# A change to a kernel

A Trainium2 kernel in raw Bass. Each change is traced through the code before it is run; then its result is given, and at the end why.

## The inputs

From the reference program:

~~~python
D_MODEL = 1024
BATCH = 1
SEQ = 256
DEPTH = 1
SSD_INNER = D_MODEL
SSD_HEAD_DIM = 64
SSD_HEADS = SSD_INNER // SSD_HEAD_DIM
SSD_GROUPS = 4
SSD_STATE = 128
SSD_CHUNK = 128
SSD_CONV = 4
SSD_BC = SSD_GROUPS * SSD_STATE
SSD_CONV_CH = SSD_INNER + 2 * SSD_BC
DT_MIN = 0.001
DT_MAX = 0.1
ATT_HEAD_DIM = 64
ATT_HEADS = D_MODEL // 128
ATT_INNER = ATT_HEADS * ATT_HEAD_DIM
Q_BLOCK = 128
N_GROUPS = 4
EXPERTS_PER_GROUP = 4
N_EXPERTS = N_GROUPS * EXPERTS_PER_GROUP
TOP_K = 2
EXPERT_FF = D_MODEL // 2
IN_SIZES = (SSD_INNER, SSD_CONV_CH, SSD_HEADS, ATT_INNER, ATT_INNER, ATT_INNER, ATT_HEADS, D_MODEL, D_MODEL)
N_IN = sum(IN_SIZES)
N_MOD = 6
DEEPNORM_ALPHA = (2 * DEPTH) ** 0.25
DEEPNORM_BETA = (8 * DEPTH) ** -0.25
LN_EPS = 1e-5
DEPTH_2 = 2
HEAD_DIM = 64
ROPE_THETA = 10000.0
NORM_EPS = 1e-6
QUERY_BLOCK = 128
N_MEM = 256
SWA_HEADS = 8
SWA_KV_HEADS = 2
SWA_WINDOW = 128
NSA_HEADS = 8
NSA_KV_GROUPS = 2
NSA_CMP_BLOCK = 32
NSA_CMP_STRIDE = 16
NSA_SEL_BLOCK = 64
def setup_inputs(seed=0):
    out = dict(first_inputs(seed))
    for name, value in second_inputs(seed + 1).items():
        if name != "x":
            out[name + "_2"] = value
    return out
def setup_inputs(seed=0):
    import zlib
    import numpy as np
    out = dict(_drawn_inputs(seed))
    spreads = {}
    factors = {'b_mod': 3.553,
     'conv_b': 5.441,
     'd_skip': 3.688,
     'ssd_norm_w': 4.55,
     'b_router_group': 6.046,
     'b_router_expert': 8.0,
     'swa_sinks_2': 3.651,
     'nsa_pe_k_2': 8.0,
     'mla_q_norm_2': 3.851,
     'norm_xattn_2': 3.464}
    for name, (base, spread) in spreads.items():
        noise = np.random.default_rng([zlib.crc32(name.encode()), seed]).standard_normal(out[name].shape)
        drawn = base * np.exp(spread * noise) if base else spread * noise
        out[name] = jnp.asarray(drawn.astype(out[name].dtype))
    for name, factor in factors.items():
        out[name] = (out[name] * factor).astype(out[name].dtype)
    return out
~~~

## The kernel

This version passes the check below. Parts that the changes do not touch are left out, as marked.

~~~python
from contextlib import ExitStack
import numpy as np
import concourse.bass as bass
from concourse import mybir
F32 = mybir.dt.float32
F32R = mybir.dt.float32r
I32 = mybir.dt.int32
ALU = mybir.AluOpType
ACT = mybir.ActivationFunctionType
AX_X = mybir.AxisListType.X
P = 128
SEQ = 256
TB = SEQ // P
D = 1024
KD = D // P
HALF = 512
# ... lines 17 to 36 left out
HEADS, HD = 8, 64
# ... lines 38 to 40 left out
MLA_Q, MLA_KV, MLA_QK, MLA_ROPE = 384, 256, 96, 32
XH, XD = 4, 128
# ... lines 43 to 54 left out
    def __init__(self, ap, full, free, given=0):
        self.ap, self.full, self.free, self.given = ap, full, free, given
# ... lines 57 to 59 left out
    def turn(self, name, rnd=0):
# ... lines 61 to 68 left out
    def nth(self, part, name, rnd=0):
        return self.start[part] + rnd * self.per[part] + self.uses[part].index(name) + 1
class Steps:
    def __init__(self, eng, sem):
        self.eng, self.sem, self.base, self.n, self.rnd, self.per = eng, sem, 0, 0, 0, 0
    def begin(self, rnd, per):
        self.n, self.rnd, self.per = 0, rnd, per
# ... lines 76 to 80 left out
    def end(self, rounds=1):
        assert rounds == 1 or self.n == self.per, (self.n, self.per)
        self.base += rounds * self.n
        self.n, self.rnd, self.per = 0, 0, 0
class Named:
    def __init__(self, sem, **parts):
        self.sem, self.parts, self.start, total = sem, {}, {}, 0
        for part, (rounds, names) in parts.items():
            self.parts[part], self.start[part] = names, total
            total += rounds * len(names)
        self.total = total
    def at(self, part, name, rnd=0):
# ... lines 93 to 99 stand in the diff
PAIR_CHUNKS = ["gate0", "up0", "gate1", "up1", "down0", "down1"]
GATE_CHUNKS = [f"g{i}" for i in range(6)]
LAYER_CHUNKS = ([f"in{i}" for i in IN_ORDER] + ["g0", "qb", "kvb", "g1", "g2", "cmp", "g3", "g4", "g5"]
                + ["bra", "brb", "brc", "memk", "out0", "out1", "memv", "xq", "xo"]
                + [f"gu{i}" for i in range(KFF // 2)] + [f"fd{i}" for i in range(6)])
FOX_STEPS = [("fox", pp, qb) for pp in range(2) for qb in range(TB)]
SWA_STEPS = [("swa", pp, qb) for pp in range(2) for qb in range(TB)]
CMP_STEPS = [("cmp", 0, qb) for qb in range(TB)]
SEL_STEPS = [("sel", pp, qb) for pp in range(2) for qb in range(TB)]
WIN_STEPS = [("win", pp, qb) for pp in range(2) for qb in range(TB)]
MLA_STEPS = [("mla", pp, qb) for pp in range(2) for qb in range(TB)]
X_STEPS = [("x", 0, qb) for qb in range(TB)]
# ... lines 112 to 114 left out
SPLIT_X = [f"{tag}{i}" for tag, n in (("mix", 4), ("oa", 2), ("ob", 2), ("oc", 2), ("mem", 4), ("mg", 4), ("hx", 4), ("ox", 2), ("hf", 4)) for i in range(n)]
# ... lines 116 to 131 left out
def place_chunks():
    place, at, landed = {}, 0, [0] * SLOTS
    for part, (rounds, names) in PARTS.items():
        per = [0] * SLOTS
        for j, name in enumerate(names):
            per[(at + j) % SLOTS] += 16 * PIECES.get(name, 1) * (name != "unused")
        seen = [0] * SLOTS
        for j, name in enumerate(names):
# ... lines 140 to 148 left out
def two_blocks(nc, t, out):
    with ExitStack() as ctx, nc.allow_non_contiguous_dma(reason="small vectors turned onto partitions"):
        def sb(name, shape, dt=F32):
            return ctx.enter_context(nc.sbuf_tensor(name, shape, dt))
        def sem(name):
            return ctx.enter_context(nc.semaphore(name))
# ... lines 155 to 157 left out
        h_rows = sb("h_rows", [P, TB, D])
# ... lines 159 to 161 left out
        tri = sb("tri", [P, SEQ])
# ... lines 163 to 174 left out
        c_col = sb("c_col", [P, KD])
        c_act = sb("c_act", [P, KD])
# ... lines 177 to 223 left out
        at = 0
        mod = view(at, 6, D)
# ... lines 226 to 245 left out
        BIAS_ROW = P - (len(MOD_CHUNKS) - len(MOD_FIRST)) * (HALF // P)
# ... lines 247 to 271 left out
        xdt = h_rows[:, :, :].rearrange("p t (h d) -> p t h d", d=SSD_P)
        PW = C_G
        at = 0
# ... lines 275 to 310 left out
        at = S_AT + 3072
        o_tmp = view(at, 4, HD)
        at += 256
        kv_rows = h_rows
        mem_rows = h_rows
# ... lines 316 to 322 left out
        high_w = {name: (early_places if name.startswith("in") else late_places)[i % 2] for i, name in enumerate(SPLIT)}
        mix_high, mix_low = view_r("mix_high", LAT_AT, KD, SEQ), view_r("mix_low", LAT_AT + KD * SEQ, KD, SEQ)
        ROT_AT, KT_AT = QT_AT - 2816, QT_AT + 2048
        o_low = {"a": view_r("oa_low", LAT_AT - 1024, KF, SEQ), "b": view_r("ob_low", SLOT, KF, SEQ), "c": view_r("oc_low", ROT_AT, KF, SEQ)}
        o_high = {"a": view_r("oa_high", ROT_AT + 1024, KF, SEQ), "b": view_r("ob_high", KT_AT, KF, SEQ), "c": view_r("oc_high", KT_AT + 1024, KF, SEQ)}
        o_low["x"], o_high["x"] = o_low["a"], o_high["a"]
        mg_high, mem_high, hf_high = (view_r(name, v, KD, SEQ) for name, v in (("mg_high", ROT_AT), ("mem_high", KT_AT + 3072), ("hf_high", QT_AT)))
        hx_high, mem_low, h_low = mem_high, view_r("mem_low", S_AT, KD, SEQ), h_t_r
        ff_high, ff_low = view_r("ff_high", KT_AT, KFF, SEQ), view_r("ff_low", TB * PW, KFF, SEQ)
        def bank(name, first, n):
            ap = ctx.enter_context(nc.psum_tensor(f"ps_{name}", [P, n * HALF], F32))
            return Bank(ap, sem(f"{name}_full"), sem(f"{name}_free"))
        G0, G1 = bank("g0", 0, 1), bank("g1", 1, 1)
        S, PT = bank("s", 2, 2), bank("p", 4, 2)
# ... lines 337 to 343 stand in the diff
            return G[i // 2 if i < len(MOD_FIRST) else i % 2]
        def mod_cols(i):
            return mod[:, i // 2, i % 2 * HALF:(i % 2 + 1) * HALF]
        def banks_of(part, tag):
            return (S, PT) if part == "layer" and tag in ASIDE else G
        M0, M1, MO, MX = (Bank(b.ap, sem(f"expert_{n}_full"), sem(f"expert_{n}_free"), given)
                          for n, b, given in (("g0", G0, 2), ("g1", G1, 1), ("o", O, 1), ("x", X, 1)))
        EXPERT_BANKS = (M0, M1, MO, MX)
        landed = [sem(f"landed{s}") for s in range(SLOTS)]
        in_x, in_small, in_ln, in_stage, in_route = (sem(n) for n in ("in_x", "in_small", "in_ln", "in_stage", "in_route"))
        in_c, in_vec = sem("in_c"), sem("in_vec")
        consts = sem("consts")
        stored = sem("stored")
        c_tanh, c_ready = sem("c_tanh"), sem("c_ready")
# ... lines 358 to 364 left out
        high_ready = Named(sem("high_ready"), layer=(LAYERS, SPLIT))
        low_ready = Named(sem("low_ready"), layer=(LAYERS, SPLIT))
        x_high = Named(sem("x_high"), layer=(LAYERS, SPLIT_X))
        ff_high_ready, ff_low_ready = sem("ff_high_ready"), sem("ff_low_ready")
        gate_tanhed, ff_used = sem("gate_tanhed"), sem("ff_used")
        picked_ready, rounds_ready, sums_cleared = sem("picked_ready"), sem("rounds_ready"), sem("sums_cleared")
        expert_landed = [sem(f"expert_landed_{name}") for name in PAIR_CHUNKS]
        expert_used = sem("expert_used")
        pick_ready, pick_g_ready = sem("pick_ready"), sem("pick_g_ready")
        expert_tanhed, expert_steps = sem("expert_tanhed"), sem("expert_steps")
        z_tanhed = sem("z_tanhed")
        norms = ["mix", "qn", "kvn", "mem", "xattn", "ffn"]
        x_ready = Named(sem("x_ready"), mid=(1, ["x"]), layer=(LAYERS, ["ffn"]))
        squares = Named(sem("squares"), first=(1, ["gy"]), layer=(LAYERS, norms), last=(1, ["out"]))
# ... lines 379 to 385 stand in the diff
        in_layer, in_mem = sem("in_layer"), sem("in_mem")
        mod_parts = sem("mod_parts")
        g_col_ready, last_used = sem("g_col_ready"), sem("last_used")
        bg_tanhed, cmp_tanhed = sem("bg_tanhed"), sem("cmp_tanhed")
        cmp_exp = sem("cmp_exp")
        last_rows, out_ready = sem("last_rows"), sem("out_ready")
        dve_steps, act_steps, pool_steps = sem("vector_steps"), sem("scalar_steps"), sem("gpsimd_steps")
        used = {}
        def chunk(eng, part, name, rnd=0):
            slot, count, per = PLACE[part, name]
            eng.wait_ge(landed[slot], count + rnd * per)
            return ring[:, slot, :]
# ... lines 398 to 401 left out
        def _(pe):
            def claim(b, name, rnd=0):
                v = b.turn(name, rnd)
                if not (isinstance(v, int) and v == 0):
                    pe.wait_ge(b.free, v)
            def begin(part):
                per = LAYER_USES if part == "layer" else {}
                for n, b in BANKS.items():
                    b.begin(part, per.get(n, 0))
            def end(rounds=1):
                for n, b in BANKS.items():
                    b.end(rounds)
            def turned(part, tag, n, rnd=0):
# ... lines 415 to 422 stand in the diff
                        for tb in range(TB):
                            ins = pe.transpose(b.ap[0:size, i * SEQ + tb * P:i * SEQ + (tb + 1) * P], piece(tb), ident[:, :])
                    ins.then_inc(b.full, 1)
            def weights(part, name, k, n, rnd=0):
                if part == "layer" and name in SPLIT:
                    return split_chunk(name, k, n, rnd)
                return keys(chunk(pe, part, name, rnd), k, n)
            def split_chunk(name, k, n, rnd):
                pe.wait_ge(low_ready.sem, low_ready.at("layer", name, rnd))
                return keys(high_w[name], k, n), keys(ring_r[:, PLACE["layer", name][0], :], k, n)
            def passes(lhs, rhs):
                return [(lhs[0], rhs[0]), (lhs[0], rhs[1]), (lhs[1], rhs[0])] if isinstance(lhs, tuple) else [(lhs, rhs)]
            def product_rows(part, name, tag, lhs, w, nk, lo, n, rnd=0, last=True, blocks=range(TB)):
                for tb in blocks:
# ... lines 437 to 439 left out
                    for k in range(nk):
                        for i, (x, a) in enumerate(both):
# ... lines 442 to 446 left out
            def product_turned(part, name, tag, rhs, w, nk, rnd=0):
                for f in range(4):
# ... lines 449 to 451 left out
                    for k in range(nk):
                        both = passes(w, rhs)
                        for i, (a, x) in enumerate(both):
# ... lines 455 to 499 left out
                    for b in range(kbs):
                        ins = pe.matmul(O.ap[:, i * width:(i + 1) * width], probs_t[:, i, b, :], v(step, i, b),
                                        start=b == 0, stop=b == kbs - 1)
                ins.then_inc(O.full, 1)
            def attention(part, steps, q, kk, v, rnd=0, width=HD, filler=None):
                for step in steps[:2]:
                    score_step(part, step, q, kk(step), rnd)
                for n, step in enumerate(steps):
                    if filler and step in FILLERS:
                        filler(FILLERS[step])
                    turn_probs(part, step, rnd)
                    if n + 2 < len(steps):
# ... lines 512 to 517 stand in the diff
                if i in MOD_SUMMED:
                    pe.wait_ge(mod_parts, MOD_SUMMED.index(i) + 1)
                    claim(b, name)
                    pe.matmul(b.ap[:, 0:HALF], tri[:, P:SEQ], mod_cols(i), start=True, stop=False)
                    used["first", name] = (mod_parts, lambda rnd: MOD_SUMMED.index(i) + 1)
                else:
                    w = keys(chunk(pe, "first", name), KD, HALF)
                    claim(b, name)
                    for k in range(KD):
# ... lines 527 to 533 stand in the diff
                    ins = pe.matmul(b.ap[:, 0:HALF], tri[0:1, P:SEQ], b_mod[0:1, 0, i * HALF:(i + 1) * HALF], start=False, stop=True)
                else:
                    for j in range(HALF // P):
                        row = BIAS_ROW + (i - len(MOD_FIRST)) * (HALF // P) + j
                        ins = pe.matmul(b.ap[:, j * P:(j + 1) * P], ident[BIAS_ROW:, row:row + 1].broadcast_to([P - BIAS_ROW, P]), stage[BIAS_ROW:, :],
                                        start=False, stop=j == HALF // P - 1)
                ins.then_inc(b.full, 1)
            for i in MOD_ORDER:
                modulation(i)
# ... lines 543 to 550 stand in the diff
            for name in ["xbc0", "xbc1", "xbc2", "xbc3", "q", "k"]:
                product_turned("first", name, name, h_t, keys(chunk(pe, "first", name), KD, HALF), KD)
            for name, i in (("v", None), ("z0", 8), ("z1", 9), ("ga0", 10), ("ga1", 11)):
                product_rows("first", name, name, h_t, keys(chunk(pe, "first", name), KD, HALF), KD, 0, HALF)
                if i:
                    modulation(i)
            def gate_half(name, tb):
                product_rows("first", name, name, h_t, keys(chunk(pe, "first", name), KD, HALF), KD, 0, HALF, last=tb == 1, blocks=(tb,))
            for b in G:
                pe.wait_ge(b.free, b.nth("first", "v"))
            pe.wait_ge(forget_ready, 1)
            attention("first", FOX_STEPS, q_t, lambda s: k_t, lambda s, i, b: v_rows[
                :, b, (2 * (2 * s[1] + i % 2) + i // 2) * HD:(2 * (2 * s[1] + i % 2) + i // 2 + 1) * HD], filler=lambda half: gate_half(*half))
            pe.wait_ge(O.free, O.nth("first", step_tag(FOX_STEPS[-1])))
            turn_rows("fox", [lambda tb, k=k: fox_o[:, tb, k * P:(k + 1) * P] for k in range(KF)])
# ... lines 566 to 623 left out
            pe.wait_ge(rows.sem, rows.at("first", "gy"))
            turn_rows("gy", [lambda tb, k=k: ssd_y[:, tb, k * P:(k + 1) * P] for k in range(KD)])
            turned("first", "gy", 4)
# ... lines 627 to 629 left out
            pe.wait_ge(rows.sem, rows.at("first", "mg"))
            turn_rows("mg", [lambda tb, k=k: gate_att[:, tb, k * P:(k + 1) * P] for k in range(KD)])
            turned("first", "mg", 4)
# ... lines 633 to 636 left out
            pe.wait_ge(rows.sem, rows.at("first", "h2"))
            turn_rows("h2", [lambda tb, k=k: h_rows[:, tb, k * P:(k + 1) * P] for k in range(KD)])
            turned("first", "h2", 4)
# ... lines 640 to 651 left out
            def gather(q, name="taken"):
                pe.wait_ge(pick_ready, q + 1)
                for j, b in enumerate((MO, MX)):
                    claim(b, name, q - 1)
                    for i in range(4):
                        k = 4 * j + i
                        for tb in range(TB):
                            ins = pe.matmul(b.ap[:, i * P:(i + 1) * P], h_rows[:, tb, k * P:(k + 1) * P], pick[:, tb, :],
                                            start=tb == 0, stop=tb == TB - 1)
                    ins.then_inc(b.full, 1)
            def scatter(start=False, stop=False):
                for tb, b in enumerate((S, PT)):
# ... lines 664 to 684 left out
            with pe.Fori(0, n_pairs) as q:
# ... lines 686 to 690 left out
                for e, b in enumerate((M0, M1)):
# ... lines 692 to 711 left out
                for e, b in enumerate((M0, M1)):
                    wd = keys(pair_weights(4 + e), KF, D)
                    pe.wait_ge(b.free, b.nth("moe", f"hidden{e}", q))
                    lanes = slice(e * SLOT_TOKENS, (e + 1) * SLOT_TOKENS)
                    for half, y in enumerate((MO, MX)):
# ... lines 717 to 731 left out
            with pe.Fori(0, LAYERS) as l:
# ... lines 733 to 735 left out
                pe.wait_ge(rows.sem, rows.at("layer", "mix", l))
                turn_rows("mix", [lambda tb, k=k: h_rows[:, tb, k * P:(k + 1) * P] for k in range(KD)], l)
# ... lines 738 to 744 left out
                pe.wait_ge(rows.sem, rows.at("layer", "lat", l))
                turn_rows("lat", [lambda tb, k=k: lat[:, tb, k * P:(k + 1) * P] for k in range(5)], l)
# ... lines 747 to 756 left out
                pe.wait_ge(rows.sem, rows.at("layer", "twice", l))
                turn_rows("nsc", [pair(kc_twice, 0, i) for i in range(4)], l)
                pe.wait_ge(rows.sem, rows.at("layer", "swa", l))
                turn_rows("swa", [pair(swa_r, 0, i) for i in range(4)] + [lambda tb: swa_r[:, tb, 512:640]], l)
# ... lines 761 to 763 left out
                pe.wait_ge(rows.sem, rows.at("layer", "nsa", l))
                turn_rows("nsr", [pair(proj, C_BQ, i) for i in range(4)], l)
                turn_rows("nsq", [pair(nsa_q, 0, i) for i in range(4)]
# ... lines 767 to 770 left out
                pe.wait_ge(rows.sem, rows.at("layer", "blk", l))
# ... lines 772 to 778 left out
                pe.wait_ge(rows.sem, rows.at("layer", "hcv", l))
# ... lines 780 to 809 left out
                pe.wait_ge(rows.sem, rows.at("layer", "mk", l))
                turn_rows("mq", [lambda tb, h=h: mla_q[:, tb, h * MLA_QK:(h + 1) * MLA_QK] for h in range(HEADS)], l, MLA_QK)
                turn_rows("mk", [lambda tb, h=h: mla_k[:, tb, h * MLA_QK:(h + 1) * MLA_QK] for h in range(HEADS)], l, MLA_QK)
                turned("layer", "mk", 4, l)
                attention("layer", MLA_STEPS, qt, lambda s: kt, lambda s, i, b: kv_rows[:, b, (4 * s[1] + i) * P + HD:(4 * s[1] + i + 1) * P], l)
                for name, src in (("a", o_a), ("b", o_b), ("c", o_c)):
                    if name == "b":
                        pe.wait_ge(rows.sem, rows.at("layer", "ob", l))
                    else:
                        pe.wait_ge(O.free, O.nth("layer", step_tag((SWA_STEPS if name == "a" else MLA_STEPS)[-1]), l))
                    turn_rows(f"o{name}", [lambda tb, k=k, s=src: s[:, tb, k * P:(k + 1) * P] for k in range(KF)], l)
                for name in "abc":
                    if name == "c":
                        pe.wait_ge(rows.sem, rows.at("layer", "mem", l))
                        turn_rows("mem", [lambda tb, k=k: mem_rows[:, tb, k * P:(k + 1) * P] for k in range(KD)], l)
# ... lines 825 to 827 left out
                pe.wait_ge(rows.sem, rows.at("layer", "merged", l))
                turn_rows("mg", [lambda tb, k=k: merged[:, tb, k * P:(k + 1) * P] for k in range(KD)], l)
                turned("layer", "mg", 4, l)
# ... lines 831 to 833 left out
                pe.wait_ge(rows.sem, rows.at("layer", "xattn", l))
                turn_rows("hx", [lambda tb, k=k: h_rows[:, tb, k * P:(k + 1) * P] for k in range(KD)], l)
# ... lines 836 to 841 left out
                turn_rows("ox", [lambda tb, k=k: o_a[:, tb, k * P:(k + 1) * P] for k in range(KF)], l)
                turned("layer", "ox", 2, l)
                product_wide("layer", "xo", (o_high["x"], o_low["x"]), l)
                pe.wait_ge(rows.sem, rows.at("layer", "ffn", l))
                turn_rows("hf", [lambda tb, k=k: h_rows[:, tb, k * P:(k + 1) * P] for k in range(KD)], l)
# ... lines 847 to 851 left out
                for c in range(6):
                    w = split_chunk(f"fd{c}", KF if c < 5 else KFF - 20, D, l)
                    for k in range(4 * c, min(4 * c + 4, KFF)):
                        if k % 2 == 0:
                            pe.wait_ge(ff_low_ready, l * (KFF // 2) + k // 2 + 1)
                        for tb, b in enumerate((S, PT)):
                            for half in range(2):
                                for i, (a, x) in enumerate(passes((ff_high, ff_low), w)):
# ... lines 860 to 870 left out
        def _(sync):
            last = [None] * SLOTS
            def sources(part, name, rnd):
                def cols(w, lo, n):
                    return w.rearrange("(k p) n -> p k n", p=P)[:, :, lo:lo + n]
                if part == "first":
                    if name.startswith("mod"):
                        return [t["w_mod"][0].rearrange("(p k) n -> p k n", p=P)[:, :, int(name[3:]) * HALF:(int(name[3:]) + 1) * HALF]]
                    if name == "dtf":
                        return [cols(t["w_in"][0], OFF_DT, SSD_HEADS), cols(t["w_in"][0], OFF_F, FOX_HEADS)]
                    if name == "att":
                        return [cols(t["w_att_o"][0], 0, D)]
# ... lines 883 to 885 left out
                    return [cols(t[w][0], off + i * HALF, HALF)]
                i = int(name[-1]) if name[-1].isdigit() else 0
                if name.startswith("in"):
                    return [cols(t["w_in_2"][rnd], IN_AT[i], IN_AT[i + 1] - IN_AT[i])]
                if name.startswith("gu"):
                    i = int(name[2:])
                    return [cols(t["w_gate_up_2"][rnd], i * SEQ, SEQ), cols(t["w_gate_up_2"][rnd], D_FF + i * SEQ, SEQ)]
                if name.startswith("g"):
                    return [cols(t["w_in_2"][rnd], C_G + i * HALF, HALF)]
                if name == "cmp":
                    return [t[w][rnd].rearrange("(j p) n -> p j n", p=P) for w in ("nsa_wk1_2", "nsa_wv1_2")]
                if name.startswith("fd"):
                    return [cols(t["w_down_2"][rnd][i * HALF:min((i + 1) * HALF, D_FF), :], 0, D)]
# ... lines 899 to 902 left out
                return [cols(t[w][rnd], lo, n)]
            PAIRED = ("in0", "in2")
            def load(part, name, rnd=0):
# ... lines 906 to 912 left out
                pieces = sources(part, name, rnd)
# ... lines 914 to 916 left out
                elif part == "layer" and name in PAIRED:
                    dst = ring[:, slot, :].rearrange("p (k r f d) -> p k f r d", k=KD, f=2, d=HD)
                    src = pieces[0].rearrange("p k (f r d) -> p k f r d", f=2, d=HD)
                    dsts, pieces = ([v[:, k, f] for k in range(KD) for f in range(2)] for v in (dst, src))
                else:
                    n = sum(s.shape[2] for s in pieces)
                    dst = ring[:, slot, 0:pieces[0].shape[1] * n].rearrange("p (k n) -> p k n", n=n)
                    at_n = np.cumsum([0] + [s.shape[2] for s in pieces])
                    dsts = [dst[:, :, int(at_n[j]):int(at_n[j + 1])] for j in range(len(pieces))]
                for d, s in zip(dsts, pieces):
                    sync.dma_start(d, s).then_inc(landed[slot], 16)
                last[slot] = (part, name, rnd)
            sync.dma_start(c_col[:, :], t["c"].rearrange("a (p k) -> p (a k)", p=P)).then_inc(in_c, 16)
# ... lines 930 to 937 left out
            def load_pair(p, q):
                for j, name in enumerate(PAIR_CHUNKS):
# ... lines 940 to 959 left out
            sync.dma_start(out[0].rearrange("(b p) n -> p b n", p=P), h_rows[:, :, :]).then_inc(stored, 16)
            sync.wait_ge(stored, 16)
        @block.gpsimd
        def _(pool):
# ... lines 964 to 992 left out
            pool.sem_inc(consts, 1)
# ... lines 994 to 997 left out
            for i in range(TB * SSD_GROUPS):
                b = G[i % SSD_GROUPS % 2]
                pool.wait_ge(b.free, b.nth("first", f"seg{i // SSD_GROUPS}{i % SSD_GROUPS}"))
                pool.affine_select(out=decay[:, i], in_=decay[:, i], compare_op=ALU.is_ge, fill=-MASKED, base=0,
                                   pattern=[[0, SSD_R], [1, P]], channel_multiplier=-1).then_inc(seg_cut, 1)
            for name in ["gy", "ln1", "h2"]:
                root("first", name)
            root("mid", "ln2")
            with pool.Fori(0, LAYERS) as l:
                for name in var_ready.parts["layer"]:
                    root("layer", name, l)
            root("last", "out")
# ... lines 1010 to 1015 stand in the diff
            act.dma_start(stage[BIAS_ROW:, :], t["b_mod"][0, 2 * D:].rearrange("(t p) -> t p", p=P)).then_inc(in_stage, 16)
            act.dma_start(b_mod[0:1, :, :].rearrange("p a n -> p (a n)"), t["b_mod"][:, 0:2 * D]).then_inc(in_small, 16)
            act.dma_start(x_rows[:, :, :], t["x"][0].rearrange("(b p) n -> p b n", p=P)).then_inc(in_x, 16)
            for dst, src in ((bias24[:, 0:SSD_HEADS], "dt_bias"), (bias24[:, SSD_HEADS:], "forget_b"), (a_log_b[:, :], "a_log"),
                             (d_skip_b[:, :], "d_skip"), (route_b[:, 0:N_GROUPS], "b_router_group"), (route_b[:, N_GROUPS:], "b_router_expert")):
                act.dma_start(dst, t[src].broadcast_to([P, dst.shape[1]])).then_inc(in_vec, 16)
            act.dma_start(pos_i[:, :], t["positions_2"].rearrange("a (b p) -> p (a b)", p=P)).then_inc(in_vec, 16)
            act.dma_start(route_w[:, :, 0:N_GROUPS], t["w_router_group"][0].rearrange("(k p) n -> p k n", p=P)).then_inc(in_route, 16)
            act.dma_start(route_w[:, :, N_GROUPS:], t["w_router_expert"][0].rearrange("(k p) n -> p k n", p=P)).then_inc(in_route, 16)
            def copy_turned(part, tag, n, dst, rnd=0, size=P):
                for r in range(n):
                    b = (X, O)[r % 2]
                    d = dst(r)
                    act.wait_ge(b.full, b.nth(part, f"{tag}{r}", rnd))
                    act.activation(d, b.ap[0:size, 0:d.shape[1] * SEQ].rearrange("p (k n) -> p k n", n=SEQ), ACT.Copy).then_inc(b.free, 1)
            def take(part, name, dst, func=ACT.Copy, scale=1.0, rnd=0):
                for i, b in enumerate(banks_of(part, name)):
# ... lines 1033 to 1037 left out
                    act.activation(d, src, func, scale=scale).then_inc(b.free, 1)
# ... lines 1039 to 1048 left out
            def turned_high(tag, tiles, dst, rnd, gains=None):
                for k in range(tiles):
# ... lines 1051 to 1053 left out
                    if gains is not None:
                        ins = act.activation(dst[:, k, :], b.ap[:, i * SEQ:(i + 1) * SEQ], ACT.Copy, scale=gains[:, k:k + 1])
# ... lines 1056 to 1059 left out
            def exp_step(part, step, rnd=0):
# ... lines 1061 to 1065 left out
                for i in range(4):
                    s = scores[:, n % 2, i, 0:nk]
                    ins = act.activation(s, s, ACT.Exp, bias=neg_max[:, n % 2, i:i + 1], scale=-1.0, accum_out=den[:, n % 4, i:i + 1])
                ins.then_inc(probs.sem, 1)
            def attention(part, steps, rnd=0, filler=None, between={}):
                exp_step(part, steps[0], rnd)
                for n, step in enumerate(steps):
                    if n + 1 < len(steps):
                        exp_step(part, steps[n + 1], rnd)
                    if filler and step in FILLERS:
                        filler(FILLERS[step])
                    kb = keys_of(step) // P
                    act.wait_ge(PT.full, PT.nth(part, step_tag(step), rnd))
                    act.activation(probs_t[:, :, 0:kb, :], PT.ap[:, :].rearrange("p (i b n) -> p i b n", i=4, b=2)[:, :, 0:kb, :], ACT.Copy)\
# ... lines 1080 to 1087 stand in the diff
            def conv_gate(c):
                act.wait_ge(conv_done, c + 1)
                act.activation(conv_tanh[:, 4 * c:4 * c + 4, :], conv[:, 4 * c:4 * c + 4, :], ACT.Tanh).then_inc(conv_tanhed, 1)
            for i in range(4):
                take("first", f"xbc{i}", lambda j, i=i: xbc_pad[:, 4 * i + 2 * j:4 * i + 2 * j + 2, CONV_K - 1:])
                if i == 0:
                    act.wait_ge(sp_abs, 1)
                    act.activation(a_log_b[:, :], a_log_b[:, :], ACT.Exp)
                    act.activation(sp[:, 1], sp[:, 1], ACT.Exp, scale=-1.0).then_inc(sp_exp, 1)
                    act.wait_ge(sp_one, 1)
                    act.activation(sp[:, 3], sp[:, 2], ACT.Ln).then_inc(sp_ln, 1)
                else:
# ... lines 1100 to 1104 left out
            for i in range(2):
                for tb, b in enumerate(G):
                    act.wait_ge(b.full, b.nth("first", f"z{i}"))
                    act.activation(z_silu[:, tb, i * HALF:(i + 1) * HALF], b.ap[:, :], ACT.Tanh, scale=0.5).then_inc(z_tanhed, 1)
            for i in range(2):
                take("first", f"ga{i}", lambda tb, i=i: gate_att[:, tb, i * HALF:(i + 1) * HALF], ACT.Tanh, 0.5)
            def take_gate_half(name, tb):
                b, i = G[tb], int(name[2:])
                act.wait_ge(b.full, b.nth("first", name))
                act.activation(gate_ssd[:, tb, i * HALF:(i + 1) * HALF], b.ap[:, :], ACT.Tanh, scale=0.5).then_inc(b.free, 1)
# ... lines 1115 to 1130 left out
            square_rows("first", "gy", lambda tb: ssd_y[:, tb, :], lambda tb: z_silu[:, tb, :])
            copy_turned("first", "mg", 4, lambda r: h_t[:, 2 * r:2 * r + 2, :])
            for i, name in enumerate(["ln1_g", "ln1_b", "ln2_g", "ln2_b"]):
                act.dma_start(ln_rows[:, i, :], t[name].broadcast_to([P, D])).then_inc(in_ln, 16)
            for i in (6, 7):
                b = mod_bank(i)
                act.wait_ge(b.full, b.nth("first", MOD_CHUNKS[i]))
                act.activation(mod_cols(i), b.ap[:, :], ACT.Copy).then_inc(b.free, 1)
            copy_turned("first", "h2", 4, lambda r: h_t[:, 2 * r:2 * r + 2, :])
# ... lines 1140 to 1143 left out
            def take_tokens(at_q):
                for j, b in enumerate((MO, MX)):
# ... lines 1146 to 1150 left out
            with act.Fori(0, n_pairs) as q:
                for e, b in enumerate((M0, M1)):
                    act.wait_ge(b.full, b.nth("moe", f"hidden{e}", q))
                    act.activation(expert_t[:, e, :], b.ap[:, 0:KF * SLOT_TOKENS], ACT.Tanh, scale=0.5).then_inc(expert_tanhed, 1)
# ... lines 1155 to 1157 left out
                for half, b in enumerate((MO, MX)):
                    act.wait_ge(b.full, b.nth("moe", "out", q))
                    act.activation(pair_y[:, 0, half * HALF:(half + 1) * HALF], b.ap[:, :], ACT.Copy).then_inc(b.free, 1)
            with act.Fori(0, LAYERS) as l:
# ... lines 1162 to 1174 left out
                square_rows("layer", "mix", lambda tb: x_rows[:, tb, :], lambda tb: h_rows[:, tb, :], l)
# ... lines 1176 to 1178 left out
                for at_i, i in enumerate(IN_ORDER):
# ... lines 1180 to 1187 left out
                act.activation(branch_g[:, :, :], proj[:, :, C_BG:C_QA], ACT.Tanh, scale=0.5).then_inc(bg_tanhed, 1)
                def take_gate(name):
                    i = int(name[1:])
                    take("layer", name, lambda tb: gate_t[:, tb, i * HALF:(i + 1) * HALF], ACT.Tanh, 0.5, l)
# ... lines 1192 to 1203 left out
                act.activation(cmp_h[:, 0:2].rearrange("p v g n -> p (v g n)"), X.ap[0:HD, 0:4 * CMP], ACT.Tanh, scale=0.5).then_inc(cmp_tanhed, 1)
                take_gate("g3")
                for qb in range(TB):
# ... lines 1207 to 1209 left out
                    act.activation(scores[:, n % 2, 0, 0:P], scores[:, n % 2, 0, 0:P], ACT.Exp, scale=-1.0).then_inc(cmp_exp, 1)
# ... lines 1211 to 1229 left out
                turned_high("mg", KD, mg_high, l)
# ... lines 1231 to 1234 left out
                square_rows("layer", "xattn", lambda tb: x_rows[:, tb, :], lambda tb: h_rows[:, tb, :], l)
# ... lines 1236 to 1245 left out
                square_rows("layer", "ffn", lambda tb: x_rows[:, tb, :], lambda tb: h_rows[:, tb, :], l)
# ... lines 1247 to 1251 left out
                for c in range(KFF // 2):
                    act.wait_ge(G0.full, G0.nth("layer", f"gu{c}", l))
                    act.activation(ff_tmp[:, c % 2, :], G0.ap[:, :], ACT.Tanh, scale=0.5).then_inc(gate_tanhed, 1)
# ... lines 1255 to 1261 left out
            square_rows("last", "out", lambda tb: x_rows[:, tb, :], lambda tb: h_rows[:, tb, :])
            act.dma_start(x_gain[:, :], t["norm_final_2"].rearrange("(a n) -> a n", a=1).broadcast_to([P, D])).then_inc(in_ln, 16)
        @block.vector
        def _(dve):
# ... lines 1266 to 1312 left out
            def scale_shift(v, scale, shift):
                st.done(dve.tensor_tensor(v, v, across(scale, TB), ALU.mult))
                st.settle()
                return dve.tensor_tensor(v, v, across(shift, TB), ALU.add)
            def mask_step(part, step, rnd=0):
# ... lines 1318 to 1320 left out
                scale = {"mla": MLA_QK, "x": XD}.get(kind, HD) ** -0.5
# ... lines 1322 to 1325 left out
                if kind == "x":
                    ins = dve.tensor_scalar(dst, s4, -scale, None, ALU.mult)
                else:
                    m = causal[:, P:SEQ] if qb == 0 else windowed[:, :] if kind == "swa" else causal[:, :]
                    ins = dve.scalar_tensor_tensor(dst, s4, -scale, across(m, 4), ALU.mult, ALU.add)
# ... lines 1331 to 1369 left out
            def attention(part, steps, dst, rnd=0, gate=None, width=HD, end=None, between={}):
                for step in steps[:2]:
                    mask_step(part, step, rnd)
                for n, step in enumerate(steps):
# ... lines 1374 to 1386 left out
            dve.wait_ge(c_tanh, 1)
            st.done(dve.scalar_tensor_tensor(c_act[:, :], c_act[:, :], 1.0, c_col[:, :], ALU.add, ALU.mult))
            st.settle()
            dve.tensor_scalar(c_act[:, :], c_act[:, :], 0.5, None, ALU.mult).then_inc(c_ready, 1)
            def add_modulation(i):
                slot, count, _ = PLACE["first", MOD_CHUNKS[i]]
                w, total = keys(ring[:, slot, :], KD, HALF), mod_cols(i)
                dve.wait_ge(landed[slot], count)
                for k in range(KD):
                    if k == 0:
                        ins = dve.tensor_scalar(total, w[:, k, :], c_act[:, k:k + 1], None, ALU.mult)
                    else:
                        ins = dve.scalar_tensor_tensor(total, w[:, k, :], c_act[:, k:k + 1], total, ALU.mult, ALU.add)
                    if k < KD - 1:
                        st.done(ins)
                        st.settle()
                ins.then_inc(mod_parts, 1)
            def take_modulation(i):
                b = mod_bank(i)
                dve.wait_ge(b.full, b.nth("first", MOD_CHUNKS[i]))
                plus = 0.0 if i // 2 in (0, 3) else 1.0
                dve.tensor_scalar(mod_cols(i), b.ap[:, 0:HALF], plus, None, ALU.add).then_inc(b.free, 1)
            dve.wait_ge(c_ready, 1)
            for i in MOD_SUMMED[:2]:
# ... lines 1411 to 1422 stand in the diff
            dve.tensor_copy(conv_col[:, nc_:], X.ap[:, nc_:nc_ + KD]).then_inc(X.free, 1)
            dve.wait_ge(consts, 1)
            dve.wait_ge(in_vec, 16 * 7)
            st.done(dve.tensor_copy(pos_f[:, :], pos_i[:, :]))
            st.settle()
            for tb in range(TB):
                st.done(dve.tensor_scalar(angle[:, 2, tb, :], inv_freq[:, :], pos_f[:, tb:tb + 1], None, ALU.mult))
            st.settle()
            for f, (shift, add) in enumerate(((0.0, 0.0), (0.25, float(np.pi / 2)))):
                turns, ang, r = angle[:, 3], angle[:, 2], angle[:, f]
                st.done(dve.tensor_scalar(turns, ang, float(1 / (2 * np.pi)), shift, ALU.mult, ALU.add))
                st.settle()
# ... lines 1435 to 1438 left out
                for j, part in enumerate(TURN):
# ... lines 1440 to 1454 left out
            for tb, b in enumerate(G):
# ... lines 1456 to 1512 left out
            for i in range(2):
                for tb, b in enumerate(G):
# ... lines 1515 to 1517 left out
                take_modulation(8 + i)
                add_modulation(9 + i)
            take_modulation(10)
            add_modulation(11)
            take_modulation(11)
            attention("first", FOX_STEPS, lambda s: fox_o[:, s[2], s[1] * SEQ:(s[1] + 1) * SEQ].rearrange("p (r f d) -> p f r d", f=2, d=HD))
            for half in range(2):
                for tb, b in enumerate(G):
# ... lines 1526 to 1532 left out
            for r in range(4):
                tb, half = divmod(r, 2)
                b = (X, O)[r % 2]
                hs = slice(8 * half, 8 * half + 8)
# ... lines 1537 to 1569 left out
            rms_rows("first", "gy", D, LN_EPS, lambda tb: ssd_y[:, tb, :], lambda tb: ssd_y[:, tb, :]).then_inc(rows.sem, 1)
            take_modulation(4)
            gain_turned("first", "gy", KD, y_turned, conv_col[:, nc_:])
            for i in range(2):
                for tb, b in enumerate(G):
                    cols = slice(i * HALF, (i + 1) * HALF)
                    dve.wait_ge(b.full, b.nth("first", f"so{i}"))
                    dve.scalar_tensor_tensor(gate_ssd[:, tb, cols], gate_ssd[:, tb, cols], 1.0, b.ap[:, :], ALU.add, ALU.mult).then_inc(b.free, 1)
            for b in G:
                dve.wait_ge(b.free, b.nth("first", "so1"))
            dve.tensor_tensor(gate_att[:, :, :], gate_att[:, :, :], gate_ssd[:, :, :], ALU.add).then_inc(rows.sem, 1)
            take_modulation(5)
            def residual_norm(part, name, gain, shift):
# ... lines 1583 to 1586 left out
                return scale_shift(x_rows[:, :, :], gain, shift)
            for i in range(2):
                for tb, b in enumerate(G):
                    cols = slice(i * HALF, (i + 1) * HALF)
                    dve.wait_ge(b.full, b.nth("first", f"o{i}"))
                    dve.scalar_tensor_tensor(resid[:, tb, cols], b.ap[:, :], 0.5, mod[:, 2, cols], ALU.mult, ALU.mult).then_inc(b.free, 1)
# ... lines 1593 to 1597 left out
            layer_norm("first", "h2", x_rows, h_rows)
            layer_norm_end("first", "h2", x_rows, h_rows)
            for i in (6, 7):
                dve.wait_ge(mod_bank(i).free, mod_bank(i).nth("first", MOD_CHUNKS[i]))
            scale_shift(h_rows[:, :, :], mod[:, 4, :], mod[:, 3, :]).then_inc(rows.sem, 1)
            for tb, b in enumerate(G):
# ... lines 1604 to 1695 left out
            with dve.Fori(0, n_pairs) as q:
# ... lines 1697 to 1699 left out
                for e, b in enumerate((M0, M1)):
# ... lines 1701 to 1708 left out
            for tb, b in enumerate((S, PT)):
                dve.wait_ge(b.full, b.nth("mid", "sums"))
                dve.tensor_tensor(resid[:, tb, :], b.ap[:, :], mod[:, 5, :], ALU.mult).then_inc(b.free, 1)
# ... lines 1712 to 1717 left out
            with dve.Fori(0, LAYERS) as l:
# ... lines 1719 to 1732 left out
                rms_rows("layer", "mix", D, RMS_EPS, lambda tb: x_rows[:, tb, :], lambda tb: h_rows[:, tb, :], l).then_inc(rows.sem, 1)
# ... lines 1734 to 1739 left out
                def rope(pieces, half, cos, sin):
                    at_t, made = 0, []
                    for dst, src, tb in pieces:
# ... lines 1743 to 1749 left out
                    for dst, src, tb in pieces:
                        for i in range(2):
                            part = slice(i * half, (i + 1) * half)
                            st.done(dve.tensor_tensor(dst[:, :, part], src[:, :, part], across(cos(tb), src.shape[1]), ALU.mult))
                    st.settle()
                    for (dst, src, tb), tmp in zip(pieces, made):
# ... lines 1756 to 1761 left out
                rope([(by_head(swa_r[:, tb, :]), by_head(proj[:, tb, 0:C_AV]), tb) for tb in range(TB)], hh, cos64, sin64).then_inc(rows.sem, 1)
# ... lines 1763 to 1766 left out
                dve.wait_ge(rows.sem, rows.at("layer", "swa", l))
                rope([(by_head(nsa_q[:, tb, :]), by_head(proj[:, tb, C_BQ:C_KC]), tb) for tb in range(TB)]
                     + [(by_head(nsa_k[:, tb, 0:P]), by_head(proj[:, tb, C_KS:C_VS]), tb) for tb in range(TB)]
                     + [(by_head(nsa_k[:, tb, P:]), by_head(proj[:, tb, C_KW:C_VW]), tb) for tb in range(TB)], hh, cos64, sin64).then_inc(rows.sem, 1)
# ... lines 1771 to 1773 left out
                ins.then_inc(rows.sem, 1)
                st.done(rms_rows("layer", "qn", MLA_Q, RMS_EPS, lambda tb: proj[:, tb, C_QA:C_KV], lambda tb: lat[:, tb, 0:MLA_Q], l))
                rms_rows("layer", "kvn", MLA_KV, RMS_EPS, lambda tb: proj[:, tb, C_KV:C_KR], lambda tb: lat[:, tb, MLA_Q:], l).then_inc(rows.sem, 1)
# ... lines 1777 to 1783 left out
                dve.wait_ge(rows.sem, rows.at("layer", "nsa", l))
# ... lines 1785 to 1797 left out
                ins.then_inc(rows.sem, 1)
# ... lines 1799 to 1802 left out
                for v in range(2):
                    for half in range(2):
                        lanes = slice(HD * half, HD * half + HD)
# ... lines 1806 to 1812 left out
                ins.then_inc(rows.sem, 1)
# ... lines 1814 to 1817 left out
                dve.tensor_copy(cmp_hv[:, :, :, :], cmp_h[:, 3].unsqueeze(2).broadcast_to([HD, 2, HEADS // 2, CMP])).then_inc(rows.sem, 1)
# ... lines 1819 to 1858 left out
                attention("layer", SEL_STEPS + WIN_STEPS, crossed(o_b), l, lambda s: branch(1 if s[0] == "sel" else 2)(s), end=rows.sem)
# ... lines 1860 to 1863 left out
                for j, name in enumerate("abc"):
                    for half in range(2):
                        for tb, b in enumerate(banks_of("layer", f"br{name}{half}")):
# ... lines 1867 to 1877 left out
                    if j == 0:
                        make_low("brc")
                        rms_rows("layer", "mem", D, RMS_EPS, lambda tb: mem_rows[:, tb, :], lambda tb: mem_rows[:, tb, :], l).then_inc(rows.sem, 1)
# ... lines 1881 to 1883 left out
                ins.then_inc(rows.sem, 1)
                make_low("out0")
                turned_low("mg", KD, h_low, mg_high, l)
                make_low("out1")
                for i in range(2):
                    for tb, b in enumerate(banks_of("layer", f"out{i}")):
# ... lines 1890 to 1894 left out
                rms_rows("layer", "xattn", D, RMS_EPS, lambda tb: x_rows[:, tb, :], lambda tb: h_rows[:, tb, :], l).then_inc(rows.sem, 1)
# ... lines 1896 to 1901 left out
                for half in range(2):
                    for tb, b in enumerate(banks_of("layer", f"xo{half}")):
# ... lines 1904 to 1906 left out
                rms_rows("layer", "ffn", D, RMS_EPS, lambda tb: x_rows[:, tb, :], lambda tb: h_rows[:, tb, :], l).then_inc(rows.sem, 1)
# ... lines 1908 to 1926 left out
                for tb, b in enumerate((S, PT)):
# ... lines 1928 to 1936 left out
            rms_rows("last", "out", D, RMS_EPS, lambda tb: x_rows[:, tb, :], lambda tb: h_rows[:, tb, :]).then_inc(last_rows, 1)
            dve.wait_ge(last_rows, 1)
            dve.wait_ge(in_ln, 16 * 5)
            dve.tensor_tensor(h_rows[:, :, :], h_rows[:, :, :], across(x_gain, TB), ALU.mult).then_inc(out_ready, 1)
# ... lines 1941 to 1964 left out
~~~

## The check

Each version is built for the chip and then run in the instruction-level simulator with its race detector on. The run must end, and the outputs must be finite and agree with the reference within bounds. A version can fail by a data race, a semaphore race, a deadlock, NaN or inf, wrong values, a read of memory that it has not written, or a refusal by the build. The simulator fills memory that was never written with NaN and refuses most reads of bytes that still belong to an earlier tile.

## Change 1, to the kernel above

~~~diff
--- before.py
+++ after.py
@@ -93,7 +93,7 @@
         names = self.parts[part]
         return self.start[part] + rnd * len(names) + names.index(name) + 1
 MOD_CHUNKS = [f"mod{i}" for i in range(6 * D // HALF)]
-MOD_FIRST = MOD_CHUNKS[:4]
+MOD_FIRST = [MOD_CHUNKS[i] for i in (0, 2, 1, 3)]
 MOD_SUMMED = [0, 2, 8, 9, 10, 11]
 FIRST_CHUNKS = (MOD_FIRST + ["dtf"] + [f"xbc{i}" for i in range(4)] + ["q", "k", "v", "mod8", "z0", "mod9", "z1", "mod10", "ga0", "mod11", "ga1",
                 "gs0", "att", "gs1", "mod4", "so0", "so1", "mod5", "o0", "o1", "mod6", "mod7"])
@@ -337,7 +337,7 @@
         O, X = bank("o", 6, 1), bank("x", 7, 1)
         G, BANKS = (G0, G1), {"G0": G0, "G1": G1, "S": S, "P": PT, "O": O, "X": X}
         ASIDE = ("bra1", "brb1", "brc1", "out1", "memv", "xo1")
-        MOD_ORDER = [1, 0, 2, 3]
+        MOD_ORDER = range(len(MOD_FIRST))
         def mod_bank(i):
             if i in MOD_SUMMED:
                 return (S, PT)[MOD_SUMMED.index(i) % 2]
@@ -379,7 +379,7 @@
         var_ready = Named(sem("var_ready"), first=(1, ["h", "gy", "ln1", "h2"]), mid=(1, ["ln2"]), layer=(LAYERS, norms), last=(1, ["out"]))
         rstd_ready = Named(sem("rstd_ready"), first=(1, ["h", "gy", "ln1", "h2"]), mid=(1, ["ln2"]), layer=(LAYERS, norms), last=(1, ["out"]))
         gy_ready = sem("gy_ready")
-        rows = Named(sem("rows_ready"), first=(1, ["h", "gy", "mg", "h2"]),
+        rows = Named(sem("rows_ready"), first=(1, ["h_left", "h_right", "gy", "mg", "h2"]),
                      layer=(LAYERS, ["mix", "swa", "nsa", "twice", "lat", "mk", "blk", "hcv", "ob", "mem", "merged", "xattn", "ffn"]))
         masked = Named(sem("scores_masked"), first=(1, [step_tag(s) for s in FOX_STEPS]), layer=(LAYERS, [step_tag(s) for s in LAYER_STEPS]))
         probs = Named(sem("probs_ready"), first=(1, [step_tag(s) for s in FOX_STEPS]), layer=(LAYERS, [step_tag(s) for s in LAYER_STEPS]))
@@ -415,8 +415,10 @@
                 for r in range(max(0, n - 2), n):
                     b = (X, O)[r % 2]
                     pe.wait_ge(b.free, b.nth(part, f"{tag}{r}", rnd))
-            def turn_rows(tag, pieces, rnd=0, size=P):
+            def turn_rows(tag, pieces, rnd=0, size=P, ready={}):
                 for r in range(0, len(pieces), 2):
+                    if r // 2 in ready:
+                        pe.wait_ge(*ready[r // 2])
                     b = (X, O)[r // 2 % 2]
                     claim(b, f"{tag}{r // 2}", rnd)
                     for i, piece in enumerate(pieces[r:r + 2]):
@@ -512,6 +514,7 @@
                         score_step(part, steps[n + 2], q, kk(steps[n + 2]), rnd)
                     output_step(part, step, v, rnd, width)
             begin("first")
+            pe.wait_ge(consts, 1)
             pe.wait_ge(c_ready, 1)
             def modulation(i):
                 name, b = MOD_CHUNKS[i], mod_bank(i)
@@ -527,7 +530,6 @@
                         pe.matmul(b.ap[:, 0:HALF], c_act[:, k:k + 1].broadcast_to([P, P]), w[:, k, :], start=k == 0, stop=False)
                     used["first", name] = (b, name)
                 if i == MOD_ORDER[0]:
-                    pe.wait_ge(consts, 1)
                     pe.wait_ge(in_small, 16)
                     pe.wait_ge(in_stage, 16 * 4)
                 if i < len(MOD_FIRST):
@@ -543,8 +545,8 @@
             claim(X, "conv_col")
             n = CONV_TILES * (CONV_K + 1) + KD
             pe.transpose(X.ap[:, 0:n], stage[0:n, :], ident[0:n, 0:n]).then_inc(X.full, 1)
-            pe.wait_ge(rows.sem, rows.at("first", "h"))
-            turn_rows("h", [lambda tb, k=k: h_rows[:, tb, k * P:(k + 1) * P] for k in range(KD)])
+            turn_rows("h", [lambda tb, k=k: h_rows[:, tb, k * P:(k + 1) * P] for k in range(KD)],
+                      ready={0: (rows.sem, rows.at("first", "h_left")), 2: (rows.sem, rows.at("first", "h_right"))})
             turned("first", "h", 4)
             w = chunk(pe, "first", "dtf")[:, 0:KD * 24].rearrange("p (k n) -> p k n", n=24)
             product_rows("first", "dtf", "dtf", h_t, w, KD, 0, 24)
@@ -1010,6 +1012,8 @@
         @block.scalar
         def _(act):
             st = Steps(act, act_steps)
+            act.wait_ge(in_c, 16)
+            act.activation(c_act[:, :], c_col[:, :], ACT.Tanh, scale=0.5).then_inc(c_tanh, 1)
             act.dma_start(stage[0:64, :], t["conv_w"][0].rearrange("j (t p) -> (j t) p", p=P)).then_inc(in_stage, 16)
             act.dma_start(stage[64:80, :], t["conv_b"][0].rearrange("(t p) -> t p", p=P)).then_inc(in_stage, 16)
             act.dma_start(stage[80:88, :], t["ssd_norm_w"][0].rearrange("(t p) -> t p", p=P)).then_inc(in_stage, 16)
@@ -1080,8 +1084,6 @@
                         .then_inc(PT.free, 1)
                     if n in between:
                         between[n]()
-            act.wait_ge(in_c, 16)
-            act.activation(c_act[:, :], c_col[:, :], ACT.Tanh, scale=0.5).then_inc(c_tanh, 1)
             copy_turned("first", "h", 4, lambda r: h_t[:, 2 * r:2 * r + 2, :])
             act.wait_ge(angle_ready, 1)
             act.activation(angle[:, 0:2], angle[:, 0:2], ACT.Sin).then_inc(sines_ready, 1)
@@ -1411,12 +1413,14 @@
                 add_modulation(i)
             dve.wait_ge(in_x, 16)
             layer_norm("first", "h", x_rows, h_rows)
-            for i in MOD_ORDER:
-                take_modulation(i)
-            for i in MOD_ORDER:
-                dve.wait_ge(mod_bank(i).free, mod_bank(i).nth("first", MOD_CHUNKS[i]))
             layer_norm_end("first", "h", x_rows, h_rows)
-            scale_shift(h_rows[:, :, :], mod[:, 1, :], mod[:, 0, :]).then_inc(rows.sem, 1)
+            for half, name in enumerate(("h_left", "h_right")):
+                cols = slice(half * HALF, (half + 1) * HALF)
+                for i in (half, 2 + half):
+                    take_modulation(i)
+                for i in (half, 2 + half):
+                    dve.wait_ge(mod_bank(i).free, mod_bank(i).nth("first", MOD_CHUNKS[i]))
+                scale_shift(h_rows[:, :, cols], mod[:, 1, cols], mod[:, 0, cols]).then_inc(rows.sem, 1)
             dve.wait_ge(X.full, X.nth("first", "conv_col"))
             nc_ = CONV_TILES * (CONV_K + 1)
             st.done(dve.tensor_scalar(conv_col[:, 0:nc_], X.ap[:, 0:nc_], 0.5, None, ALU.mult))
~~~

### Trace

1. The diff, hunk by hunk.
 - `MOD_FIRST` becomes mod0, mod2, mod1, mod3. This touches `FIRST_CHUNKS`, so the ring slots and the `landed` counts.
 - `MOD_ORDER` becomes `range(4)`. This touches the PE issue order over S, G0, PT, G1.
 - `rows`, part `first`, gets `h_left`, `h_right` in place of `h`.
 - `turn_rows` gets `ready`, a map from bank turn to a wait.
 - PE's `pe.wait_ge(consts, 1)` moves ahead of all modulation work.
 - The single wait for `h` becomes two waits at turns 0 and 2.
 - ACT's Tanh of `c_col` moves ahead of ACT's DMA issues.
 - DVE runs `layer_norm_end` first, then per half: two takes, two waits, one `scale_shift` on 512 columns.

2. Does reordering `MOD_FIRST` change what an index means? `modulation(i)`, `take_modulation` and `add_modulation` all name their chunk as `MOD_CHUNKS[i]`, and `MOD_CHUNKS` is untouched. `sources` takes the column from `int(name[3:])`. `chunk` and `add_modulation` find the slot by name in `PLACE`. `len(MOD_FIRST)` stays 4, so `BIAS_ROW` = 128 - 8*4 = 96 and `i < len(MOD_FIRST)` are as before. Only the load positions of mod1 and mod2 swap.

3. Can the load order now block? Loads come as mod0, mod2, mod1, mod3, dtf and on, if sync follows `FIRST_CHUNKS`; its loop and the waits in `load` are left out. DVE consumes mod0 and mod2 through `MOD_SUMMED[:2]`, needing only `c_ready` and `landed`. They release their slots by `mod_parts` 1 and 2. mod1 and mod3 release through G0.full and G1.full, incremented by PE's `modulation(1)` and `(3)`. Those need PE's mod1 and mod3 products. None of these needs a chunk placed after mod3 at position 3. Even with two slots, mod1 would follow mod0's release and mod3 would follow mod2's. No cycle appears.

4. PE order by hand. i=0: waits `mod_parts` >= 1, claims S, `matmul(..., tri[:, P:SEQ], mod_cols(0), start=True)`, then the `in_small` and `in_stage` waits because `MOD_ORDER[0]` is 0, then the bias row. i=1: chunk mod1, G[1//2] = G0. i=2: `mod_parts` >= 2, PT. i=3: G[3//2] = G1. Each bank carries one accumulation group opened by `start=True`, so no group clears another's bits. Per-bank order of use is also unchanged, one claim each.

5. Is `tri` read before it is written? The first matmul now reads `tri`, while formerly mod1's weights went first and the constants wait came afterwards. The moved `pe.wait_ge(consts, 1)` stands before the loop, so the `tri` read is covered. The later bias reads of `ident`, `stage`, `b_mod` and the `conv_col` transpose stay behind `consts`, `in_small` 16 and `in_stage` 64. Four DMAs increment `in_stage`, three at the top of ACT and the `BIAS_ROW` one. The instructions before Pool's `sem_inc(consts, 1)` are left out, so nothing printed makes Pool wait on PE.

6. ACT's early Tanh: who writes `c_col`? Sync's `c_col` DMA increments `in_c` by 16 and ACT waits for 16, the full count that the Trainium skill's DMA page asks for. The printed definitions before that DMA issue nothing, so sync does not depend on ACT there. ACT then issues the stage, bias and x DMAs, only later than before. `c_tanh` is still incremented once, and DVE still waits for it before rewriting `c_act`. The removed block took its own `in_c` wait along, and both reappear together.

7. Which columns does each DVE half need? half 0: i in (0, 2). `mod_cols(0)` = mod[:, 0, 0:512], `mod_cols(2)` = mod[:, 1, 0:512]. half 1: (1, 3) give mod[:, 0, 512:1024] and mod[:, 1, 512:1024]. `plus` is 0 for i//2 = 0 and 1 for i//2 = 1, so shift and 1+scale are right. The `scale_shift` arguments cut mod with the same `cols`. `across` is left out, but it is already called with widths of `causal[:, P:SEQ]` and `causal`, so 512-wide slices are no new kind of operand.

8. Are the mod writes visible to the same engine's reads? The vector page says the pipeline flush does not make a same-engine read-after-write safe. Each take increments its bank's free, and `dve.wait_ge(mod_bank(i).free, ...nth(...))` follows for both chunks of that half before `scale_shift`. All four are still awaited in total. Within `scale_shift`, `st.settle()` stands between mult and add on every call.

9. Is `h_rows` settled after `layer_norm_end`? The old text called `layer_norm_end` and `scale_shift` back to back, so the removed take waits never stood between them. In the new order the takes and their waits stand there, adding order. Moving the end next to `layer_norm` matches the adjacent pair for h2, which shows that the pair needs no filler. The internal rstd waits are left out; their Pool source has no printed dependence on the takes.

10. DVE against PE over the takes: DVE waits S (mod0), PT (mod2), then G0, G1. To reach mod2 PE must finish mod1, which needs only its chunk and an unused G0. PE waits for no free in this stretch, since these are the first claims. That closes the deadlock question here.

11. X bank: PE transposes `conv_col` into X before any wait for rows. Then turn 0 waits `h_left` and claims X, which needs X.free from DVE's `tensor_copy(conv_col...)`. DVE reaches that after both halves, needing X.full (already on its way). So PE really starts h0 after both halves were issued: it costs overlap, not order.

12. `ready` indices: `turn_rows` steps r = 0, 2, 4, 6, turns 0..3. Turns 0 and 1 read k = 0..3, columns 0:512, after value 1. Turns 2 and 3 read k = 4..7, columns 512:1024, after value 2. DVE's right-half writes are disjoint from the left pieces in both token blocks. Every other call keeps `ready={}`, which is never changed.

13. `rows` values: h_left 1, h_right 2, gy 3, mg 4, h2 5; the layer part starts at 5. DVE increments twice for h, then once each for gy, mg, h2: five. Could h_right's increment meet the wait for h_left? Both come from DVE's queue, which the skill's PSUM page calls strict FIFO. Between them DVE also waits for G0.free and G1.free from takes issued after the left add, and for the settle of the right mult. The printed `first` uses of gy, mg and h2 all go by name, and the printed reader of `h` is replaced.

14. Weighing. The riskiest new access is PE's early read of `h_rows` by halves, closed by `ready={0: ..., 2: ...}` together with the two counted increments. The next is the early `tri` read, closed by the moved `consts` wait. No certain or possible fault was found in the printed lines; what stays open is only left-out code that might still name `h` or use `MOD_ORDER` as a list. The forecast is that the version passes.

Verdict before the run: it passes the check (chance of passing: 91 in 100).

### Result

The version passed the check.

## Why change 1 passed

A near version failed with a data race:

~~~text
RaceCondition: Single-core race (core 0)
READ(tri) without proper synchronization with prior op WRITE(tri) which is Pool instruction #50, but this READ is only synchronized with Pool instructions through #4.
Prior Instruction I-5389 :  PL TensorScalarAffineSelect out=[dt.float32@tri_set:[[256, 128], [1, 256]]] in=[R[Pool_zero], dt.float32@tri_set:[[256, 128], [1, 256]]] base=0 pattern=[[1, 256]] channel_multiplier=-1 compare_op=AluOpType.is_ge fill_value=nan  update:S[gpsimd_steps]++1
[cut]
~~~

From that version to this one:

~~~diff
--- before.py
+++ after.py
@@ -515,4 +515,5 @@
                     output_step(part, step, v, rnd, width)
             begin("first")
+            pe.wait_ge(consts, 1)
             pe.wait_ge(c_ready, 1)
             def modulation(i):
@@ -530,5 +531,4 @@
                     used["first", name] = (b, name)
                 if i == MOD_ORDER[0]:
-                    pe.wait_ge(consts, 1)
                     pe.wait_ge(in_small, 16)
                     pe.wait_ge(in_stage, 16 * 4)
~~~

The change makes `MOD_ORDER` start at 0. Because 0 is in `MOD_SUMMED`, PE's first modulation product is `pe.matmul(b.ap[:, 0:HALF], tri[:, P:SEQ], mod_cols(i), start=True, stop=False)`, which reads `tri`. Its other waits are `c_ready` and `mod_parts`. None of these printed waits counts Pool's writing of `tri`.

In the passing kernel the order was `[1, 0, 2, 3]`. Product 1 reads `c_act` and `w`, and the `consts` wait inside `if i == MOD_ORDER[0]:` came after those matmuls but before any read of `tri`. The new order moves the `tri` read ahead of that position. The wait therefore has to go up too, to `pe.wait_ge(consts, 1)` just after `begin("first")`.

The near version left it inside the `if`. Its message reports a READ of `tri` against Pool instruction #50, an affine select whose output is `tri`, while the read was synchronized with Pool only through #4. The printed part does not name the reader; likely it is the mod0 matmul. The two versions differ only in where this wait stands.

The rule that a read must be ordered after another engine's write comes from the message. The Trainium skill's architecture page also says that engines synchronize only through semaphores. No run here was on a chip.

The trace in hindsight. Step 5 decided it: it saw that the first matmul now reads `tri` and closed the question with the moved wait, the very line that the near version lacks. Step 14 ranks the `h_rows` halves above `tri`, although step 11 had already shown that h0's claim of X waits for a DVE copy issued after both halves; the near run puts the weight on `tri`. The recount holds: four `in_stage` DMAs, `BIAS_ROW` 96, five `rows` increments. Steps 3, 5 and 9 rested partly on left-out code: sync's load loop, Pool's writes before `sem_inc(consts, 1)`, and the rstd waits. The pass settles for the simulator that these do not break, and that no left-out line fails over `h` or over `MOD_ORDER` as a range.

To carry over. When a loop's order changes and a wait sits inside an `if` keyed to the first trip, check what the new first trip reads before it reaches that wait.
